# A change to a kernel

A Trainium2 kernel in raw Bass. Each change is traced through the code before it is run; then its result is given, and at the end why.

## The inputs

From the reference program:

~~~python
D_MODEL = 1024
BATCH = 1
SEQ = 512
DEPTH = 1
HEAD_DIM = 64
N_BRANCHES = 4
BRANCH_WIDTH = D_MODEL // 4
A_HEADS = BRANCH_WIDTH // HEAD_DIM
A_PATTERNS = ((128, 1), (512, 4), (2048, 16))
A_BLOCK = 128
B_HEADS = BRANCH_WIDTH // HEAD_DIM
B_LATENT = D_MODEL // 16
IDX_HEADS = 8
IDX_DIM = 32
TOPK_MAX = 256
TOPK_DIV = 4
Q_BLOCK = 128
C_HEADS = 4
C_KEY_DIM = 32
C_VAL_DIM = BRANCH_WIDTH // C_HEADS
C_GATE_RANK = 16
C_GATE_TAU = 16.0
C_CHUNK = 64
D_HEADS = 4
D_HEAD_SIZE = BRANCH_WIDTH // D_HEADS
D_DECAY_RANK = 16
D_ICLR_RANK = 16
D_GATE_RANK = 32
D_GN_EPS = 64e-5
D_IN_WIDTH = 3 * BRANCH_WIDTH + D_DECAY_RANK + D_ICLR_RANK + D_GATE_RANK
RPB_BUCKETS = 32
RPB_MAX_DIST = 2048
RPB_HEADS = A_HEADS + B_HEADS
MOE_GROUPS = 4
MOE_PER_GROUP = 8
MOE_EXPERTS = MOE_GROUPS * MOE_PER_GROUP
MOE_TOPK = 2
MOE_HIDDEN = 256
DN_ALPHA = (2 * DEPTH) ** 0.25
DN_BETA = (8 * DEPTH) ** -0.25
LN_EPS = 1e-5
IN_WIDTH = sum(w for _, w in IN_SPLITS)
DEPTH_2 = 2
GRID_W = 64
def setup_inputs(seed=0):
    out = dict(first_inputs(seed))
    for name, value in second_inputs(seed + 1).items():
        if name != "x":
            out[name + "_2"] = value
    return out
def setup_inputs(seed=0):
    import zlib
    import numpy as np
    out = dict(_drawn_inputs(seed))
    spreads = {}
    factors = {'b_kv_gain': 3.473,
     'c_norm_gain': 3.212,
     'd_w2': 3.517,
     'd_a0': 3.596,
     'd_k_k': 8.0,
     'd_k_a': 3.297,
     'd_gn_w': 4.162,
     'd_gn_b': 8.0,
     'router_g_bias': 6.278,
     'router_e_bias': 6.493,
     'norm_mem_g_2': 8.0,
     'ret_norm_g_2': 6.73,
     'pool_scale_2': 4.256,
     'na_q_norm_g_2': 8.0,
     'na_k_norm_g_2': 8.0,
     'na_rpb_2': 56.615,
     'mem_q_norm_g_2': 8.0,
     'mem_k_norm_g_2': 8.0,
     'norm_ffn_g_2': 2.965}
    for name, (base, spread) in spreads.items():
        noise = np.random.default_rng([zlib.crc32(name.encode()), seed]).standard_normal(out[name].shape)
        drawn = base * np.exp(spread * noise) if base else spread * noise
        out[name] = __import__('jax').numpy.asarray(drawn.astype(out[name].dtype))
    for name, factor in factors.items():
        out[name] = (out[name] * factor).astype(out[name].dtype)
    return out
~~~

## The kernel

This version passes the check below. Parts that the changes do not touch are left out, as marked.

~~~python
import math
from contextlib import ExitStack, contextmanager
import numpy as np
import concourse.bass as bass
from concourse import mybir
F32 = mybir.dt.float32
F32R = mybir.dt.float32r
ALU = mybir.AluOpType
ACT = mybir.ActivationFunctionType
AX = mybir.AxisListType
SEQ, D, FF, LAYERS, EXPERTS = 512, 1024, 2816, 2, 32
KT = D // 128
# ... lines 13 to 28 left out
_widths = dict(ident=128, ones=128, blk64=128, gla_mask=128, up_same=128, up_other=128, low_same=128, up=128,
# ... lines 30 to 35 left out
P1 = dict(ln_g=0, ln_b=16, kv_gain=32, a_bias=33, c_norm=34, mu=36, w0=43, a0=45, k_k=47, k_a=49, r_k=51, gn_w=53,
          gn_b=55)
P1_COLS = 57
P2 = dict(mix=0, mem=8, ffn=16, ret=24, pool=26, naq=28, nak=29, memq=30, memk=31, decay=32)
P2_COLS = 40
T1 = dict(aq=0, ak=2, bq=4, iq=6, ckv=8, ik=9, low=10, cq=11, ck=12, cg=13, dr=15, dk=17, dv=19)
T1_TILES = 21
T2 = dict(rq=0, rk=2, rg=4, pv=6, nq=8, nk=10, mq=12)
# ... lines 44 to 54 left out
class Stream:
# ... lines 56 to 86 left out
    def divide(self, pool):
        for c in range(self.n_split, self.to_split):
# ... lines 89 to 92 left out
            pool.tensor_tensor(self.hi[:, s, :], self.raw[:, s, :], self.zero[:, 0:1].to_broadcast([128, CHUNK]),
# ... lines 94 to 124 left out
def stage(k, *names, drained=False):
    nc = k.nc
    with ExitStack() as ctx:
        sems = [ctx.enter_context(nc.semaphore(n)) for n in names]
# ... lines 129 to 134 left out
def memory(k, **shapes):
    with ExitStack() as ctx:
        out = []
        for name, shape in shapes.items():
            dt = F32
            if shape[0] in ("r", "i"):
                dt, shape = (F32R if shape[0] == "r" else mybir.dt.int32), shape[1:]
            k.tensors += 1
            out.append(ctx.enter_context(k.nc.sbuf_tensor(f"{name}_{k.tensors}", [128, *shape], dt)))
        yield out[0] if len(out) == 1 else out
def const(k, name, rows=slice(0, 128)):
    return k.consts[rows, CONST[name]:CONST[name] + _widths[name]]
def split_start(k):
    names = ("zeroed", "consts_in", "x_in", "rounded_x", "split_x")
    def scalar(act, zeroed, consts_in, x_in, rounded_x, split_x):
        for t in range(KT):
            act.dma_start(k.res[:, t, :], k.dram["xT"][:, t, :]).then_inc(x_in, 16)
        act.dma_start(k.consts[:, :], k.dram["consts"]).then_inc(consts_in, 16)
        act.dma_start(k.par1[:, :], k.dram["params1"]).then_inc(consts_in, 16)
        act.dma_start(k.mats1[:, :], k.dram["mats1"]).then_inc(consts_in, 16)
        act.wait_ge(consts_in, 48)
    def gpsimd(pool, zeroed, *_):
        pool.wait_ge(zeroed, 1)
    def tensor(pe, t, zeroed, consts_in, x_in, rounded_x, split_x):
        pe.wait_ge(split_x, t + 1)
    def vector(dve, zeroed, consts_in, x_in, rounded_x, split_x):
        dve.memset(k.ws.zero[:, :], 0.0).then_inc(zeroed, 1)
        dve.memset(k.eps[:, 0:1], 1e-5).then_inc(zeroed, 1)
        dve.memset(k.eps[:, 1:2], 1e-6).then_inc(zeroed, 1)
        dve.memset(k.eps[:, 2:3], 64e-5).then_inc(zeroed, 1)
        dve.memset(k.eps[:, 3:4], 1.0).then_inc(zeroed, 1)
        dve.memset(k.eps[:, 4:5], 1e-5 / ALPHA ** 2).then_inc(zeroed, 1)
        for t in range(KT):
            if t == 0:
                dve.wait_ge(x_in, 16 * KT)
            dve.tensor_copy(k.xh[:, t, :], k.res[:, t, :]).then_inc(rounded_x, 1)
            dve.wait_ge(rounded_x, t + 1)
            dve.tensor_tensor(k.xl[:, t, :], k.res[:, t, :], k.xh[:, t, :].bitcast(F32), ALU.subtract).then_inc(
                split_x, 1)
    return names, dict(scalar=scalar, gpsimd=gpsimd, tensor=tensor, vector=vector)
def project(k, tiles, out, token_major, moving=None, n_moving=SEQ, first=None, aside=None):
    ws = k.ws
    moving = moving or (k.xh, k.xl)
    nt = n_moving // 128
    ws.plan(tiles * KT + sum(KT * w // 128 for _, w in token_major))
    first_names, first_run = first or ((), {})
    aside_names, aside_run = aside or ((), {})
    with stage(k, "product_ready", "product_copied", "rows_ready", "rows_copied", *first_names, *aside_names) as (
            block, product_ready, product_copied, rows_ready, rows_copied, *sems):
        first_sems, aside_sems = sems[:len(first_names)], sems[len(first_names):]
        @block.sync
        def _(sp):
            if "sync" in first_run:
                first_run["sync"](sp, *first_sems)
            if "loads" in aside_run:
                aside_run["loads"](sp, *aside_sems)
            ws.load(sp)
        @block.scalar
        def _(act):
            if "scalar" in first_run:
                first_run["scalar"](act, *first_sems)
            if "scalar" in aside_run:
                aside_run["scalar"](act, *aside_sems)
        @block.gpsimd
        def _(pool):
            if "gpsimd" in first_run:
                first_run["gpsimd"](pool, *first_sems)
            ws.divide(pool)
        @block.tensor
        def _(pe):
            if "tensor_start" in first_run:
                first_run["tensor_start"](pe, *first_sems)
            for j in range(tiles):
                if j >= 2:
                    pe.wait_ge(product_copied, j - 1)
                for t in range(KT):
                    if j == 0 and "tensor" in first_run:
                        first_run["tensor"](pe, t, *first_sems)
                    last = ws.product(pe, k.bank[j % 2][:, 0:n_moving],
                                      (moving[0][:, t, 0:n_moving], moving[1][:, t, 0:n_moving]), t == 0, t == KT - 1)
# ... lines 215 to 220 stand in the diff
                for t in range(KT):
                    still = [(moving[0][:, t, 128 * q:128 * q + 128], moving[1][:, t, 128 * q:128 * q + 128])
                             for q in range(nt)]
                    last = ws.product_tm(pe, [k.bank[4 + q][:, 0:width] for q in range(nt)], still, width // 128,
                                         t == 0, t == KT - 1)
                last.then_inc(rows_ready, 1)
        @block.vector
        def _(dve):
            if "vector" in first_run:
                first_run["vector"](dve, *first_sems)
            for j in range(tiles):
                dve.wait_ge(product_ready, j + 1)
                dve.tensor_copy(out[:, j, 0:n_moving], k.bank[j % 2][:, 0:n_moving]).then_inc(product_copied, 1)
                if j == tiles // 2 and "vector" in aside_run:
                    aside_run["vector"](dve, *aside_sems)
            for m, (rows, width) in enumerate(token_major):
                dve.wait_ge(rows_ready, m + 1)
                for q in range(nt):
                    last = dve.tensor_copy(rows[:, q, :], k.bank[4 + q][:, 0:width])
                last.then_inc(rows_copied, 1)
@contextmanager
def norm_buffers(k, n=SEQ, mean=False):
    with memory(k, nrm=((13 if mean else 4), n)) as b:
        yield b[:, 0:2, :], b[:, 0:3, :], b[:, 3, :], b[:, 4, :] if mean else None, b[:, 5:13, :] if mean else None
def norm_programs(k, src, gain, bias, eps, mean, buffers, hi=None, lo=None, out=None, n=SEQ, loads=()):
    ones = const(k, "ones")
    sq, y, rstd, mu, cent = buffers
    x = cent if mean else src
    names = ("summed", "mean_ready", "centred", "squared", "square_used", "log_ready", "rstd_ready", "norm_scaled",
             "norm_rounded", "tile_done", "norm_order", "loads_in")
    def sync(sp, summed, mean_ready, centred, squared, square_used, log_ready, rstd_ready, scaled,
             rounded, tile_done, order, loads_in):
        for dst, from_dram in loads:
            sp.dma_start(dst, from_dram).then_inc(loads_in, 16)
    def tensor_start(pe, summed, mean_ready, centred, squared, square_used, log_ready, rstd_ready, scaled,
                     rounded, tile_done, order, loads_in):
        if mean:
            for t in range(KT):
                last = pe.matmul(k.bank[0][:, 0:n], ones, src[:, t, :], start=t == 0, stop=t == KT - 1)
            last.then_inc(summed, 1)
        for t in range(KT):
            pe.wait_ge(squared, t + 1)
            pe.matmul(k.bank[1][:, 0:n], ones, sq[:, t % 2, :], start=t == 0, stop=t == KT - 1).then_inc(
                square_used, 1)
    def tensor(pe, t, summed, mean_ready, centred, squared, square_used, log_ready, rstd_ready, scaled,
               rounded, tile_done, order, loads_in):
        pe.wait_ge(tile_done, t + 1)
    def scalar(act, summed, mean_ready, centred, squared, square_used, log_ready, rstd_ready, scaled,
               rounded, tile_done, order, loads_in):
        for t in range(KT):
            if mean:
                act.wait_ge(centred, t + 1)
            if t >= 2:
                act.wait_ge(square_used, t - 1)
            act.activation(sq[:, t % 2, :], x[:, t, :], ACT.Square).then_inc(squared, 1)
        act.wait_ge(square_used, KT)
        act.activation(rstd, k.bank[1][:, 0:n], ACT.Ln, scale=1.0 / D, bias=eps).then_inc(log_ready, 1)
        act.wait_ge(log_ready, 1)
        act.activation(rstd, rstd, ACT.Exp, scale=-0.5).then_inc(rstd_ready, 1)
        if hi is not None:
            if loads:
                act.wait_ge(loads_in, 16 * len(loads))
            for t in range(KT):
                act.wait_ge(scaled, t + 1)
                act.activation(hi[:, t, :], y[:, t % 3, :], ACT.Identity, scale=gain(t),
                               bias=0.0 if bias is None else bias(t)).then_inc(rounded, 1)
    def vector(dve, summed, mean_ready, centred, squared, square_used, log_ready, rstd_ready, scaled,
               rounded, tile_done, order, loads_in):
        if mean:
            dve.wait_ge(summed, 1)
            dve.tensor_scalar(mu, k.bank[0][:, 0:n], 1.0 / D, None, ALU.mult).then_inc(mean_ready, 1)
            dve.wait_ge(mean_ready, 1)
            for t in range(KT):
                dve.tensor_tensor(cent[:, t, :], src[:, t, :], mu, ALU.subtract).then_inc(centred, 1)
        dve.wait_ge(rstd_ready, 1)
        if loads:
            dve.wait_ge(loads_in, 16 * len(loads))
        for i in range(KT + 1):
            if i < KT:
                if i >= 3:
                    dve.wait_ge(tile_done, i - 2)
                dve.tensor_tensor(y[:, i % 3, :], x[:, i, :], rstd, ALU.mult).then_inc(scaled, 1)
            t = i - 1
            if t < 0:
                continue
            dve.wait_ge(scaled, t + 1)
            if out is not None:
                last = dve.tensor_scalar(out[:, t, :], y[:, t % 3, :], gain(t), bias(t), ALU.mult, ALU.add)
                if hi is not None:
                    last.then_inc(order, 1)
                    dve.wait_ge(order, t + 1)
                    dve.wait_ge(rounded, t + 1)
                    last = dve.tensor_tensor(lo[:, t, :], out[:, t, :], hi[:, t, :].bitcast(F32), ALU.subtract)
            else:
                dve.wait_ge(rounded, t + 1)
                last = dve.scalar_tensor_tensor(lo[:, t, :], y[:, t % 3, :], gain(t), hi[:, t, :].bitcast(F32),
                                                ALU.mult, ALU.subtract)
            last.then_inc(tile_done, 1)
    return names, dict(sync=sync, tensor_start=tensor_start, tensor=tensor, scalar=scalar, vector=vector)
# ... lines 320 to 341 left out
def merge(k, scale_residual, x_dram=None):
    ws = k.ws
    with memory(k, yh=("r", KT, SEQ), yl=("r", KT, SEQ), mh=("r", KT, SEQ), ml=("r", KT, SEQ), sig=(2, SEQ),
# ... lines 345 to 428 left out
def attention(k, units, outs, strip_loads=(), strips_per=1):
# ... lines 430 to 436 left out
    with memory(k, att_p=(3, SEQ), att_t=(2, SEQ), att_s=(3, 4)) as (prob, probt, small), \
# ... lines 438 to 468 left out
                    last.then_inc(turned, 1)
                w = i - 3
                if w >= 0:
                    u = units[w]
                    pe.wait_ge(turned_copied, w + 1)
                    if u["pair"] >= 2:
                        pe.wait_ge(pair_copied, u["pair"] - 1)
                    nj = u["n"] // 128
                    for j in range(nj):
                        last = pe.matmul(pair_bank(u["pair"])[u["rows"], u["cols"]], u["values"][j],
                                         probt[:, w % 2, 128 * j:128 * j + 128], start=j == 0, stop=j == nj - 1)
                    last.then_inc(unit_done, 1)
        @block.scalar
        def _(act):
            for i in range(n_units + 2):
                if i < n_units:
                    u = units[i]
                    act.wait_ge(biased, i + 1)
                    act.activation(prob[:, i % 3, 0:u["n"]], prob[:, i % 3, 0:u["n"]], ACT.Exp,
                                   bias=small[:, i % 3, 0:1], accum_out=small[:, i % 3, 1:2]).then_inc(exp_ready, 1)
                v = i - 2
                if v >= 0:
                    n = units[v]["n"]
                    act.wait_ge(turned, v + 1)
                    if v >= 2:
                        act.wait_ge(unit_done, v - 1)
                    act.activation(probt[:, v % 2, 0:n], turn_bank(v)[:, 0:n], ACT.Copy).then_inc(turned_copied, 1)
        @block.vector
        def _(dve):
            step = Order(dve, order)
            waited = -1
            for i in range(n_units + 1):
                if i < n_units:
                    u = units[i]
                    p = prob[:, i % 3, 0:u["n"]]
                    dve.wait_ge(scores_ready, i + 1)
                    if i >= 3:
                        dve.wait_ge(turned, i - 2)
                    if u["strip"] is not None and u["strip"] != waited:
                        waited = u["strip"]
                        dve.wait_ge(strip_sem[waited % 2], 16 * (waited // 2 + 1))
                    s = score_bank(i)[:, 0:u["n"]]
                    if u["bias"] is None:
                        step(dve.tensor_scalar(p, s, u["scale"], None, ALU.mult))
                    else:
                        step(dve.scalar_tensor_tensor(p, s, u["scale"], u["bias"], ALU.mult, ALU.add))
                    if u["select"] is not None:
                        step(dve.tensor_tensor(p, p, u["select"], ALU.add))
                    dve.tensor_reduce(small[:, i % 3, 0:1], p, AX.X, ALU.max, negate=True).then_inc(biased, 1)
                v = i - 1
                if v >= 0:
                    b, n = v % 3, units[v]["n"]
                    dve.wait_ge(exp_ready, v + 1)
                    step(dve.reciprocal(small[:, b, 2:3], small[:, b, 1:2]))
                    dve.tensor_scalar(prob[:, b, 0:n], prob[:, b, 0:n], small[:, b, 2:3], None, ALU.mult).then_inc(
                        probs_ready, 1)
                    pair = units[v]["pair"]
                    if last_of_pair[pair] == v and pair >= 1:
                        dve.wait_ge(unit_done, last_of_pair[pair - 1] + 1)
                        dve.tensor_copy(outs[pair - 1], pair_bank(pair - 1)[:, :]).then_inc(pair_copied, 1)
            pair = units[-1]["pair"]
# ... lines 530 to 555 stand in the diff
    with memory(k, hn_sq=(2, SEQ), hn_r=(len(jobs), SEQ)) as (sq, r), \
            stage(k, "squared", "summed", "log_ready", "rstd_ready", "finished", "vector_order") as (
                block, squared, summed, log_ready, rstd_ready, finished, order):
        @block.tensor
        def _(pe):
            for i, n in enumerate(width):
                pe.wait_ge(squared, i + 1)
                pe.matmul(k.bank[i][:, 0:n], blk, sq[:, i % 2, 0:n], start=True, stop=True).then_inc(summed, 1)
        @block.scalar
        def _(act):
            for i, n in enumerate(width):
                if i >= 2:
                    act.wait_ge(summed, i - 1)
                act.activation(sq[:, i % 2, 0:n], jobs[i]["src"], ACT.Square).then_inc(squared, 1)
            for i, n in enumerate(width):
                act.wait_ge(summed, i + 1)
                act.activation(r[:, i, 0:n], k.bank[i][:, 0:n], ACT.Ln, scale=jobs[i]["scale"],
                               bias=jobs[i]["eps"]).then_inc(log_ready, 1)
            for i, n in enumerate(width):
                act.wait_ge(log_ready, i + 1)
                act.activation(r[:, i, 0:n], r[:, i, 0:n], ACT.Exp, scale=-0.5).then_inc(rstd_ready, 1)
        @block.vector
        def _(dve):
            step = Order(dve, order)
            for i, n in enumerate(width):
                dve.wait_ge(rstd_ready, i + 1)
                jobs[i]["finish"](dve, step, r[:, i, 0:n]).then_inc(finished, 1)
                dve.wait_ge(finished, i + 1)
def gained(src, gain):
    def finish(dve, step, rstd):
        step(dve.tensor_tensor(src, src, rstd, ALU.mult))
        return dve.tensor_scalar(src, src, gain, None, ALU.mult)
    return finish
def turn(k, jobs):
    with stage(k, "turned", "turned_copied") as (block, turned, turned_copied):
        @block.tensor
        def _(pe):
            for i, (_, srcs) in enumerate(jobs):
                if i >= 2:
                    pe.wait_ge(turned_copied, i - 1)
                for j, s in enumerate(srcs):
                    last = pe.transpose(k.bank[i % 2][:, 128 * j:128 * j + 128], s, const(k, "ident"))
                last.then_inc(turned, 1)
        @block.vector
        def _(dve):
            for i, (out, srcs) in enumerate(jobs):
                dve.wait_ge(turned, i + 1)
                dve.tensor_copy(out, k.bank[i % 2][:, 0:128 * len(srcs)]).then_inc(turned_copied, 1)
def select_keys(k, pj, lowt, select):
    heads, keep = 8, 128
    with memory(k, ix_rel=(4, SEQ), ix_score=(3, SEQ), ix_top=(3, 8)) as (rel, score, top), \
            stage(k, "score_ready", "rel_ready", "rel_used", "step_done") as (
                block, score_ready, rel_ready, rel_used, step_done):
        units = [(i, h) for h in range(heads) for i in (1, 2, 3)]
        @block.tensor
        def _(pe):
            for u, (i, h) in enumerate(units):
                if u >= 4:
                    pe.wait_ge(rel_ready, u - 3)
                rows = slice(32 * (h % 4), 32 * (h % 4) + 32)
# ... lines 616 to 628 left out
        def _(dve):
# ... lines 630 to 644 left out
            for n in range(2 * (keep // 8) + 3):
                for s, best, out in tiles:
                    if done >= 3:
                        dve.wait_ge(step_done, done - 2)
                    if n == 0:
                        last = dve.tensor_scalar(s, s, heads ** -0.5, None, ALU.mult)
# ... lines 651 to 661 left out
def mixers_ab(k, pj, av, bias_dram):
# ... lines 663 to 665 left out
    head_norm(k, [dict(src=kv, scale=1.0 / 64, eps=k.eps[:, 1:2], finish=gained(kv, g))])
    with memory(k, low_t=(4, 128), kv_t=(4, 128), strips=(2, STRIP)) as (lowt, kvt, strips):
# ... lines 668 to 672 left out
        units, loads = [], []
        for head in range(8):
            b, h = divmod(head, 4)
            rows = slice(64 * (h % 2), 64 * (h % 2) + 64)
            loads.append((strips[:, head % 2, :],
                          bass.AP(tensor=bias_dram.tensor, offset=128 * 1024 * head + 127,
                                  ap=[[1023, 128], [1, STRIP]])))
            for i in range(4):
# ... lines 681 to 688 left out
                units.append(dict(q=q, keys=keys, n=n, scale=0.125, strip=head, values=values, pair=2 * b + h // 2,
                                  bias=strips[:, head % 2, 384 - 128 * i:384 - 128 * i + n],
                                  select=select[:, i - 1, 0:n] if b and i else None, rows=rows, cols=tiles[i]))
        attention(k, units, [yb[:, 0, :], yb[:, 1, :], yb[:, 2, :], yb[:, 3, :]], strip_loads=loads)
# ... lines 693 to 712 left out
def mixer_c(k, pj, cv):
# ... lines 714 to 716 left out
    with memory(k, cum=(SEQ,), dec=(8,), e_tmp=(SEQ,), qd=(SEQ,), ki=(SEQ,), ku=(SEQ,), kut=(4, 128), att=(4, 4, 128),
                st=(8, 256)) as (cum, dec, tmp, qd, ki, ku, kut, att, st):
        with stage(k, "gate_ready", "abs_ready", "exp_ready", "log_ready", "cum_ready", "decays_ready",
# ... lines 720 to 738 left out
            def _(dve):
# ... lines 740 to 751 left out
                last = chunked(cum[:, :])[:, :, 63:64].to_broadcast([128, 8, 64])
# ... lines 753 to 761 left out
        with stage(k, "att_ready", "att_masked", "update_ready", "silu_ready", "states_ready", "out_ready",
# ... lines 763 to 796 left out
            def _(dve):
                step = Order(dve, order)
                heads = const(k, "gla_heads")
                for n in range(8):
                    dve.wait_ge(update_ready, 8)
                    upd = k.bank[update_bank(n)][:, update_cols(n)]
                    if n < 7:
                        step(dve.tensor_tensor(st[:, n + 1, :], upd, heads, ALU.mult))
# ... lines 805 to 807 left out
                mask = const(k, "gla_mask").rearrange("p (a t) -> p a t", a=1).to_broadcast([128, 4, 128])
# ... lines 809 to 821 left out
    head_norm(k, [dict(src=k.yb[:, 4 + p, :], scale=1.0 / 64, eps=k.eps[:, 1:2], finish=finish(p))
                  for p in range(2)])
def mixer_d(k, pj, av, cv):
# ... lines 825 to 838 left out
    with memory(k, tl=(SEQ,), zs=(2, 4)) as (tl, zs):
# ... lines 840 to 848 left out
        with stage(k, "inner_ready", "low_ready", "sigmoids_ready", "gates_copied", "vector_order") as (
                block, inner_ready, low_ready, sigmoids_ready, gates_copied, order):
            @block.scalar
            def _(act):
                act.activation(tl[0:16, :], low[0:16, :], ACT.Tanh).then_inc(inner_ready, 1)
                act.activation(tl[32:48, :], low[32:48, :], ACT.Copy).then_inc(inner_ready, 1)
# ... lines 855 to 882 left out
        with stage(k, "squared", "summed", "norm_ready", "exponent_ready", "exps_ready", "exps_used",
# ... lines 884 to 908 left out
            def _(dve):
# ... lines 910 to 918 left out
                for p in range(2):
# ... lines 920 to 924 left out
                    mid = tmp2[:, 0:4].rearrange("p (c t) -> p c t", t=1).to_broadcast([128, 4, 128])
# ... lines 926 to 968 left out
        head_norm(k, [dict(src=y[p], scale=1.0 / 64, eps=k.eps[:, 2:3], finish=finish(p)) for p in range(2)])
def delta_chunks(k, at, bt, kt, rt, vt, btt, ktt, zs, free):
    SETS, LAG = 15, 3
    four = lambda ap: ap.rearrange("p (h t) -> p h t", h=4)
    wide = lambda name, n: const(k, name).rearrange("p (a t) -> p a t", a=1).to_broadcast([128, n, 128])
    rows = [slice(64 * (h % 2), 64 * (h % 2) + 64) for h in range(4)]
# ... lines 975 to 981 left out
    before = lambda c, n: SETS * (c // 2) + n
    with memory(k, d_own=(9, SEQ), d_r=(2, 256), d_u=(2, 256), d_z=(2, 64)) as (own, rr_all, uu_all, z), \
# ... lines 984 to 987 left out
        for lane in range(2):
# ... lines 989 to 991 left out
            lanes.append(dict(ed=ed, el=el, md=md, nt=nt, bi=bi, ki=ki, s1=s1, s2=s2, s3=el, s4=md, s5=ed, pq=pq,
# ... lines 993 to 1156 left out
def moe(k, gain1, bias1, gain2, bias2):
# ... lines 1158 to 1168 left out
    with memory(k, raw=(3, CHUNK), work=(13 * SEQ,), gh=("r", 2, KT * ROWS), gl=("r", 2, KT * ROWS), xtm=(4, D),
# ... lines 1170 to 1368 left out
        def _(act):
            def rounds(c):
# ... lines 1371 to 1376 left out
                act.activation(g_hi[c % 4], g_raw[c % 4], ACT.Copy).then_inc(g_rounded, 1)
            def rows_back(n):
                act.wait_ge(rows_turned, n + 1)
                act.activation(xtm[:, n // 2, halves[n % 2]], k.bank[2 + n % 2][:, :], ACT.Copy).then_inc(rows_out, 1)
            def round_rows(b):
                for half in range(2):
# ... lines 1383 to 1385 left out
                    act.activation(gh[:, b % 2, halves[half]], k.bank[2 + half][:, :], ACT.Copy).then_inc(x_rounded, 1)
            def y_out_low(b):
# ... lines 1388 to 1390 left out
                act.activation(y_rows[b % 2][:, 0:SEQ], k.bank[4][:, :], ACT.Copy).then_inc(y_low, 1)
# ... lines 1392 to 1430 left out
        def _(dve):
# ... lines 1432 to 1435 left out
            bc = lambda ap, n: ap.to_broadcast([128, 4, n])
# ... lines 1437 to 1449 left out
            spread = pick[:, :, :].rearrange("p q (g a) -> p (q g) a", a=1).to_broadcast([128, 16, 8])
# ... lines 1451 to 1455 left out
            rank8 = const(k, "rank8").rearrange("p (a e) -> p a e", a=1).to_broadcast([128, 4, 32])
# ... lines 1457 to 1472 left out
            rk, ob, ex, turn, row, blk = (at[:, j, :] for j in range(6))
# ... lines 1474 to 1481 left out
            ends = upto.rearrange("p (b e) -> p b e", b=1).to_broadcast([128, OVERFLOW, 32])
            blocks = numbers[:, 0:OVERFLOW].rearrange("p (b e) -> p b e", e=1).to_broadcast([128, OVERFLOW, 32])
# ... lines 1484 to 1489 left out
            every = rank[:, :, :].rearrange("p (a q) e -> p a (q e)", a=1).to_broadcast([128, 2, 128])
# ... lines 1491 to 1493 left out
            for of, out in ((base, ob), (numbers[:, 0:32], ex)):
                step(dve.tensor_tensor(by_expert, by_pick,
                                       of.rearrange("p (a e) -> p a e", a=1).to_broadcast([128, 8, 32]), ALU.mult))
# ... lines 1497 to 1500 left out
            step(dve.scalar_tensor_tensor(row, turn, -float(ROWS), rk, ALU.mult, ALU.add))
# ... lines 1502 to 1505 left out
            spread8 = lambda ap, n: ap.rearrange("p (b e) -> p b e", e=1).to_broadcast([128, 8, n])
            first = lambda n: numbers[:, 0:n].rearrange("p (b e) -> p b e", b=1).to_broadcast([128, 8, n])
            dve.tensor_tensor(work[:, 3 * D:4 * D].rearrange("p (b e) -> p b e", e=128), first(128), spread8(row, 128),
# ... lines 1509 to 1566 left out
def retention(k, pj, rv):
    par = lambda n, j=0: k.par2[:, P2[n] + j:P2[n] + j + 1]
    rotate = const(k, "rotate")
    with memory(k, decays=(4, STRIP)) as decays:
        with memory(k, tabs=(2 * SEQ + 2 * STRIP,), rot_t=(SEQ,), lgam=(3, 8)) as (tabs, tmp, lgam):
# ... lines 1572 to 1617 left out
        with memory(k, wsc=(2, 4, SEQ)) as wsc:
# ... lines 1619 to 1664 left out
    head_norm(k, [dict(src=k.yb[:, p, :], scale=1.0 / 64, eps=k.eps[:, 1:2], finish=finish(p)) for p in range(2)])
def pooling(k, pj, loads):
    n = SEQ + 16
    with memory(k, padded=(2, n), sums=(2, n), share=(2, SEQ)) as (padded, sums, share):
        with stage(k, "counts_in", "loads_in", "vector_order") as (block, counts_in, loads_in, order):
            @block.sync
            def _(sp):
# ... lines 1672 to 1674 left out
                for dst, src in loads:
                    sp.dma_start(dst, src).then_inc(loads_in, 16)
                sp.wait_ge(loads_in, 16 * len(loads))
# ... lines 1678 to 1699 left out
def grid_bias(k, layer, bias_dram, tab, made):
    names = ("rows_in", "bias_ready", "bias_copied", "bias_stored")
    def loads(sp, rows_in, *_):
        sp.dma_start(made[64:96, :], k.dram["na_rows"]).then_inc(rows_in, 16)
        sp.dma_start(tab[64:96, :], k.dram["na_rpb"][layer, :, :]).then_inc(rows_in, 16)
    def scalar(act, rows_in, bias_ready, bias_copied, bias_stored):
        act.wait_ge(bias_copied, 8)
        act.dma_start(bias_dram, made[0:60, :]).then_inc(bias_stored, 16)
        act.wait_ge(bias_stored, 16)
    def tensor(pe, rows_in, bias_ready, bias_copied, bias_stored):
        pe.wait_ge(rows_in, 32)
        for j in range(8):
            if j >= 2:
                pe.wait_ge(bias_copied, j - 1)
            pe.matmul(k.bank[2 + j % 2][0:60, :], tab[64:96, :], made[64:96, 512 * j:512 * j + 512], start=True,
                      stop=True).then_inc(bias_ready, 1)
    def vector(dve, rows_in, bias_ready, bias_copied, bias_stored):
        for j in range(8):
            dve.wait_ge(bias_ready, j + 1)
            dve.tensor_copy(made[0:60, 512 * j:512 * j + 512], k.bank[2 + j % 2][0:60, :]).then_inc(bias_copied, 1)
    return names, dict(loads=loads, scalar=scalar, tensor=tensor, vector=vector)
def grid_bias_loads(bias, bias_dram):
    out = []
    for half in range(2):
        for h in range(4):
            src = bass.AP(tensor=bias_dram.tensor, offset=15 * 4096 * h, ap=[[64, 64], [4096, 15], [1, 64]])
            out.append((bias[64 * half:64 * half + 64, h, half:half + 15, :], src))
    return out
def layer(k, i, bias_dram):
    par = lambda n, j=0: k.par2[:, P2[n] + j:P2[n] + j + 1]
    eps = k.eps[:, 1:2]
    with memory(k, yb=(KT, SEQ)) as k.yb:
        with memory(k, pj2=(T2_TILES, SEQ), rv=(4, 256), nv=(4, 256), mk=(2, 256), mv=(2, 256)) as (
                pj, rv, nv, mk, mv):
            with memory(k, memt=(KT, 256)) as memt:
                with memory(k, tab=(60,), made=(4096,)) as (tab, made), norm_buffers(k) as buffers:
                    norm = norm_programs(k, k.res, lambda t: par("mix", t), None, eps, False, buffers, k.xh, k.xl,
                                         loads=[(k.par2[:, :], k.dram["params2"][i, :, :]),
                                                (k.mats2[:, :], k.dram["mats2"][i, :, :]),
                                                (memt[:, :, :], k.dram["memT"])])
                    project(k, T2_TILES, pj, [(rv, 256), (nv, 256)], first=norm,
                            aside=grid_bias(k, i, bias_dram, tab, made))
                with memory(k, memh=("r", KT, 256), meml=("r", KT, 256)) as (memh, meml), \
# ... lines 1743 to 1746 left out
            for name, gain in (("nq", "naq"), ("nk", "nak"), ("mq", "memq")):
                for p in range(2):
                    src = pj[:, T2[name] + p, :]
                    jobs.append(dict(src=src, scale=1.0 / 64, eps=eps, finish=gained(src, par(gain))))
            for p in range(2):
                jobs.append(dict(src=mk[:, p, :], scale=1.0 / 64, eps=eps, finish=gained(mk[:, p, :], par("memk"))))
            head_norm(k, jobs)
            retention(k, pj, rv)
            with memory(k, na_bias=(4, 16, 64)) as bias:
                pooling(k, pj, grid_bias_loads(bias, bias_dram))
                units = []
                for h in range(4):
                    rows = slice(64 * (h % 2), 64 * (h % 2) + 64)
                    for q in range(4):
                        cols = slice(128 * q, 128 * q + 128)
                        b = bias[:, h, 7 - 2 * q:15 - 2 * q, :].rearrange("p r c -> p (r c)")
                        units.append(dict(q=pj[rows, T2["nq"] + h // 2, cols], keys=pj[rows, T2["nk"] + h // 2, :],
                                          n=SEQ, scale=0.125, bias=b, select=None, strip=None, rows=rows, cols=cols,
                                          values=[nv[:, j, 64 * h:64 * h + 64] for j in range(4)], pair=h // 2))
                for h in range(4):
                    rows = slice(64 * (h % 2), 64 * (h % 2) + 64)
                    for q in range(4):
                        cols = slice(128 * q, 128 * q + 128)
                        units.append(dict(q=pj[rows, T2["mq"] + h // 2, cols], keys=mk[rows, h // 2, :], n=256,
# ... lines 1771 to 1775 left out
def feed_forward(k, gain, eps):
    ws = k.ws
    nf = FF // 128
    with memory(k, fh=("r", nf, SEQ), fl=("r", nf, SEQ), work=(3, SEQ)) as (fh, fl, work):
# ... lines 1780 to 1785 left out
            @block.sync
            def _(sp):
                ws.load(sp)
            @block.gpsimd
            def _(pool):
                ws.divide(pool)
            @block.tensor
            def _(pe):
                norm["tensor_start"](pe, *norm_sems)
                for j in range(nf):
                    if j >= 2:
                        pe.wait_ge(pair_read, j - 1)
                    for m, done in ((0, act_ready), (1, lin_ready)):
                        for t in range(KT):
                            if j == 0 and m == 0:
                                norm["tensor"](pe, t, *norm_sems)
                            last = ws.product(pe, k.bank[2 * (j % 2) + m][:, :], (k.xh[:, t, :], k.xl[:, t, :]),
                                              t == 0, t == KT - 1)
                        last.then_inc(done, 1)
            @block.scalar
            def _(act):
                norm["scalar"](act, *norm_sems)
                for j in range(nf):
                    act.wait_ge(act_ready, j + 1)
                    act.activation(silu[:, j % 2, :], k.bank[2 * (j % 2)][:, :], ACT.Silu).then_inc(silu_ready, 1)
            @block.vector
            def _(dve):
                norm["vector"](dve, *norm_sems)
                step = Order(dve, order)
                for j in range(nf):
                    dve.wait_ge(silu_ready, j + 1)
                    dve.wait_ge(lin_ready, j + 1)
                    dve.tensor_tensor(mid[:, 0, :], silu[:, j % 2, :], k.bank[2 * (j % 2) + 1][:, :],
                                      ALU.mult).then_inc(pair_read, 1)
                    dve.wait_ge(pair_read, j + 1)
                    step(dve.tensor_copy(fh[:, j, :], mid[:, 0, :]))
                    step(dve.tensor_tensor(fl[:, j, :], mid[:, 0, :], fh[:, j, :].bitcast(F32), ALU.subtract))
        add_product(k, nf, fh, fl, 1.0)
def store_out(k, c0):
    ws = k.ws
    end = c0 + LAYERS * LAYER_CHUNKS
    with stage(k, "stored") as (block, stored):
        @block.sync
        def _(sp):
            sp.dma_start(k.dram["outT"], k.res[:, :, :]).then_inc(stored, 16)
            sp.wait_ge(stored, 16)
            for c in (end + 1, end + 2):
                sp.wait_ge(ws.loaded[c % SLOTS], 16 * (c // SLOTS + 1))
def build(nc, dram):
    with ExitStack() as ctx:
        k = Kernel(nc, dram)
        k.bank = [ctx.enter_context(nc.psum_tensor(f"bank{b}", [128, 512], F32)) for b in range(8)]
        k.ws = Stream(nc, ctx, dram["weights"])
        k.ws.limit = FIRST_CHUNKS
        k.xh, k.xl, k.res, k.consts, k.par1, k.par2, k.mats1, k.mats2, k.eps = ctx.enter_context(memory(
            k, xh=("r", KT, SEQ), xl=("r", KT, SEQ), res=(KT, SEQ), consts=(CONSTS,), par1=(P1_COLS,),
            par2=(P2_COLS,), mats1=(548,), mats2=(256,), eps=(5,)))
        bias_dram = nc.dram_tensor("distance_bias", (8, 128, 1024), F32, kind="Internal").ap()
        k.rows_dram = nc.dram_tensor("token_rows", (SEQ, D), F32, kind="Internal").ap()
        k.picked_dram = nc.dram_tensor("picked_rows", (2 * SEQ, D), F32, kind="Internal").ap()
# ... lines 1846 to 1852 stand in the diff
                mixer_c(k, pj, cv)
                mixer_d(k, pj, av, cv)
            merge(k, ALPHA, k.dram["xT"])
        par = lambda n, j: k.par1[:, P1[n] + j:P1[n] + j + 1]
        moe(k, lambda t: par("ln_g", t), lambda t: par("ln_b", t), lambda t: par("ln_g", 8 + t),
            lambda t: par("ln_b", 8 + t))
        c0 = k.ws.blocks // 16
        with nc.Fori(0, LAYERS) as i:
            k.ws.turn = i * LAYER_CHUNKS
            layer(k, i, grid_dram)
            assert k.ws.blocks == 16 * (c0 + LAYER_CHUNKS)
        store_out(k, c0)
def fm_blocks(w):
    k, f = w.shape
    return w.reshape(k // 128, 128, f // 128, 128).transpose(2, 0, 1, 3).reshape(-1, 128, 128)
def tm_blocks(w):
    k, f = w.shape
    return w.reshape(k // 128, 128, f // 128, 128).transpose(0, 2, 1, 3).reshape(-1, 128, 128)
def merge_blocks(gate, branch):
    g = gate.reshape(8, 128, 4, 8, 128).transpose(3, 2, 0, 1, 4)
    b = branch.reshape(4, 2, 128, 8, 128).transpose(3, 0, 1, 2, 4)
    return np.concatenate([g, b], axis=2).reshape(-1, 128, 128)
def pair_blocks(a, b):
    x = fm_blocks(a).reshape(-1, 8, 128, 128)
    y = fm_blocks(b).reshape(-1, 8, 128, 128)
    return np.stack([x, y], axis=1).reshape(-1, 128, 128)
def weight_stream(v):
    w = v["w_in"][0]
    off = dict(aq=0, ak=256, av=512, bq=768, ckv=1024, iq=1088, ik=1344, iw=1376, cq=1384, ck=1512, cv=1640,
               ca=1896, cg=1912, dr=2168, dk=2424, dv=2680, dw=2936, da=2952, dg=2968, gate=3000)
    def cols(name, n):
        return w[:, off[name]:off[name] + n]
    low = np.zeros((D, 128), np.float32)
    low[:, 0:16] = cols("dw", 16)
    low[:, 32:48] = cols("da", 16)
    low[:, 64:96] = cols("dg", 32)
    low[:, 96:112] = cols("ca", 16)
    low[:, 112:120] = cols("iw", 8)
    fm = np.concatenate([cols("aq", 256), cols("ak", 256), cols("bq", 256), cols("iq", 256), cols("ckv", 64),
                         cols("ckv", 64)] + [cols("ik", 32)] * 4 + [low, cols("cq", 128), cols("ck", 128),
                         cols("cg", 256), cols("dr", 256), cols("dk", 256), cols("dv", 256)], axis=1)
    parts = [fm_blocks(fm), tm_blocks(cols("av", 256)), tm_blocks(cols("cv", 256)),
             merge_blocks(cols("gate", 4 * D), v["w_branch"][0]), fm_blocks(v["w_out"][0]),
             np.zeros((8, 128, 128), np.float32)]
    for e in range(EXPERTS):
        parts.append(tm_blocks(np.concatenate([v["moe_w_gate"][0, e], v["moe_w_up"][0, e]], axis=1)))
        parts.append(tm_blocks(v["moe_w_down"][0, e]))
    for l in range(LAYERS):
        w2 = v["w_in_2"][l]
        sec = [w2[:, 256 * n:256 * n + 256] for n in range(9)]
        rq, rk, rv, rg, pv, nq, nk, nv, mq = sec
        parts += [fm_blocks(np.concatenate([rq, rk, rg, pv, nq, nk, mq], axis=1)), tm_blocks(rv), tm_blocks(nv),
                  fm_blocks(v["w_mem_kv_2"][l][:, 0:256]), tm_blocks(v["w_mem_kv_2"][l][:, 256:512]),
                  merge_blocks(v["w_gate_2"][l], v["w_branch_2"][l]), fm_blocks(v["w_out_2"][l]),
                  pair_blocks(v["w_ffn_in_2"][l][:, 0:FF], v["w_ffn_in_2"][l][:, FF:2 * FF]),
                  fm_blocks(v["w_ffn_out_2"][l])]
    parts.append(np.zeros((16 * SPARE, 128, 128), np.float32))
    s = np.concatenate(parts, axis=0)
    assert s.shape[0] == 16 * (CHUNKS + SPARE)
    return np.ascontiguousarray(s.reshape(-1, 16, 128, 128).transpose(0, 2, 1, 3).reshape(-1, 128, CHUNK))
# ... lines 1913 to 1983 left out
def device_arrays(v):
# ... lines 1985 to 1993 left out
    tab = np.zeros((34, 8), f32)
    tab[0:32] = v["rpb_table"]
    tab[32, 0:4] = 1.0
    tab[33, 4:8] = 1.0
    a["rpb"] = tab
# ... lines 1999 to 2037 left out
def kernel(**inputs):
# ... lines 2039 to 2042 left out
    dram = {k: nc.dram_tensor(k, x.shape, F32, kind="ExternalInput").ap() for k, x in arrays.items()}
    dram["outT"] = nc.dram_tensor("outT", (128, 8, SEQ), F32, kind="ExternalOutput").ap()
# ... lines 2045 to 2048 left out
~~~

## The check

Each version is built for the chip and then run in the instruction-level simulator with its race detector on. The run must end, and the outputs must be finite and agree with the reference within bounds. A version can fail by a data race, a semaphore race, a deadlock, NaN or inf, wrong values, a read of memory that it has not written, or a refusal by the build. The simulator fills memory that was never written with NaN and refuses most reads of bytes that still belong to an earlier tile.

## Change 1, to the kernel above

~~~diff
--- before.py
+++ after.py
@@ -215,6 +215,8 @@
                 last.then_inc(product_ready, 1)
                 if j == tiles // 2 and "tensor" in aside_run:
                     aside_run["tensor"](pe, *aside_sems)
+                if 6 <= j < 14 and "tensor_heads" in aside_run:
+                    aside_run["tensor_heads"](pe, *aside_sems, heads=[j - 6])
             for m, (_, width) in enumerate(token_major):
                 if m:
                     pe.wait_ge(rows_copied, m)
@@ -530,26 +532,33 @@
             dve.wait_ge(unit_done, n_units)
             dve.tensor_copy(outs[pair], pair_bank(pair)[:, :]).then_inc(pair_copied, 1)
 def distance_bias(k, bias_dram, rows, tab, out):
-    names = ("rows_in", "bias_ready", "bias_copied", "bias_stored")
+    names = ("rows_in", "bias_ready", "bias_copied", "bias_even", "bias_odd")
     def loads(sp, rows_in, *_):
         sp.dma_start(rows[0:34, :], k.dram["dist_rows"]).then_inc(rows_in, 16)
         sp.dma_start(tab[0:34, :], k.dram["rpb"]).then_inc(rows_in, 16)
-    def scalar(act, rows_in, bias_ready, bias_copied, bias_stored):
-        act.wait_ge(bias_copied, 2)
+    def scalar(act, rows_in, bias_ready, bias_copied, bias_even, bias_odd):
+        stored = (bias_even, bias_odd)
         for h in range(8):
-            row = out[h:h + 1, :].rearrange("p (a x) -> p a x", a=1).to_broadcast([1, 128, 1024])
-            act.dma_start(bias_dram[h:h + 1, :, :], row).then_inc(bias_stored, 16)
-        act.wait_ge(bias_stored, 128)
-    def tensor(pe, rows_in, bias_ready, bias_copied, bias_stored):
-        pe.wait_ge(rows_in, 32)
-        for j in range(2):
-            pe.matmul(k.bank[2 + j][0:8, :], tab[0:34, :], rows[0:34, 512 * j:512 * j + 512], start=True,
-                      stop=True).then_inc(bias_ready, 1)
-    def vector(dve, rows_in, bias_ready, bias_copied, bias_stored):
-        for j in range(2):
-            dve.wait_ge(bias_ready, j + 1)
-            dve.tensor_copy(out[0:8, 512 * j:512 * j + 512], k.bank[2 + j][0:8, :]).then_inc(bias_copied, 1)
-    return names, dict(loads=loads, scalar=scalar, tensor=tensor, vector=vector)
+            for j in range(2):
+                act.wait_ge(bias_ready, 2 * h + j + 1)
+                if h >= 2 and j == 0:
+                    act.wait_ge(stored[h % 2], 16 * (h // 2))
+                act.activation(out[:, h % 2, 512 * j:512 * j + 512], k.bank[2 + j][:, :], ACT.Copy).then_inc(
+                    bias_copied, 1)
+            act.wait_ge(bias_copied, 2 * h + 2)
+            act.dma_start(bias_dram[h, :, :], out[:, h % 2, :]).then_inc(stored[h % 2], 16)
+        for s in stored:
+            act.wait_ge(s, 64)
+    def tensor(pe, rows_in, bias_ready, bias_copied, bias_even, bias_odd, heads):
+        if 0 in heads:
+            pe.wait_ge(rows_in, 32)
+        for h in heads:
+            for j in range(2):
+                if h:
+                    pe.wait_ge(bias_copied, 2 * h - 1 + j)
+                pe.matmul(k.bank[2 + j][:, :], tab[0:34, h:h + 1].to_broadcast([34, 128]),
+                          rows[0:34, 512 * j:512 * j + 512], start=True, stop=True).then_inc(bias_ready, 1)
+    return names, dict(loads=loads, scalar=scalar, tensor_heads=tensor)
 def head_norm(k, jobs):
     blk = const(k, "blk64")
     width = [job["src"].shape[-1] for job in jobs]
@@ -1846,7 +1855,7 @@
         grid_dram = nc.dram_tensor("grid_bias", (60, 4096), F32, kind="Internal").ap()
         with memory(k, yb=(KT, SEQ)) as k.yb:
             with memory(k, pj=(T1_TILES, SEQ), av=(4, 256), cv=(4, 256)) as (pj, av, cv):
-                with memory(k, rows=(1024,), tab=(8,), bias_rows=(1024,)) as (rows, tab, bias_rows):
+                with memory(k, rows=(1024,), tab=(8,), bias_rows=(2, 1024)) as (rows, tab, bias_rows):
                     project(k, T1_TILES, pj, [(av, 256), (cv, 256)], first=split_start(k),
                             aside=distance_bias(k, bias_dram, rows, tab, bias_rows))
                 mixers_ab(k, pj, av, bias_dram)
~~~

### Trace

1. The hunks in order.
 - In `project`, the PE loop gains a call to `aside_run["tensor_heads"]` for `6 <= j < 14` with `heads=[j - 6]`.
 - In `distance_bias`, `bias_stored` is replaced by `bias_even` and `bias_odd`. The copies out of banks 2 and 3 move from DVE to ACT. The matmul produces 128 rows per head from a broadcast column of `tab`. `out` is indexed `[:, h % 2, ...]`, and the stores are `[128, 1024]` plain copies on the ACT queue.
 - In `build`, `bias_rows` grows from `(1024,)` to `(2, 1024)`.

2. Do the call signatures match? `names` has five entries, so `aside_sems` has five. `loads(sp, rows_in, *_)` and the five-name `scalar` fit, and `tensor_heads(pe, *aside_sems, heads=[..])` fits `tensor(pe, ..., heads)`. The returned dict has no "tensor" or "vector" key, and both uses in `project` are guarded by `in aside_run`. `grid_bias` has no "tensor_heads" key, so the second layer type keeps its single call at `j == tiles // 2`. Its four names are unchanged.

3. Does every head run? `T1_TILES = 21`, so j = 6 to 13 all occur and give heads 0 to 7. That is 16 matmuls and 16 `bias_ready` increments. ACT's largest wait is h=7, j=1: `2 * 7 + 1 + 1 = 16`, which is met. The call sits after `last.then_inc(product_ready, 1)` and the function has its own locals, so `last` in `project` is not disturbed.

4. Are banks 2 and 3 free during this stage? Products use `k.bank[j % 2]`, banks 0 and 1. The token-major part uses `k.bank[4 + q]`, banks 4 to 7. `split_start` names no bank. Only the aside touches 2 and 3.

5. PE overwriting a bank while ACT reads it. Matmul (h, j) must follow the copy of (h-1, j), which is copy number 2(h-1)+j+1 = 2h-1+j. The code says `pe.wait_ge(bias_copied, 2 * h - 1 + j)`.
 - h=0: no wait, the banks are fresh in this stage.
 - h=1: waits 1 then 2. h=4: waits 7 then 8. h=7: waits 13 then 14.
 
 ACT is strict FIFO and increments on completion, so the count identifies the copies. While ACT reads bank 2, PE may write bank 3. The Trainium skill (PSUM) makes collisions a matter of bank and quadrant, so different banks are clean. The reverse direction, ACT reading before the write is finished, is held by `act.wait_ge(bias_ready, 2 * h + j + 1)`, attached to the matmul itself.

6. Reuse of `out[:, h % 2, :]` against the store that reads it. At h=2, j=0: `act.wait_ge(stored[0], 16)`, after one DMA on that semaphore. At h=3: `stored[1]` 16. At h=6: `stored[0]` 48, three DMAs (h=0,2,4). At h=7: `stored[1]` 48. The j=1 half follows in ACT's program order behind that wait. Each parity semaphore has at most one DMA in flight, because the next DMA of that parity is issued only after this wait. So the skill's warning about two in-flight DMAs sharing one semaphore does not apply. Each gets four increments of 16, and the final `act.wait_ge(s, 64)` is exact.

7. Does the store read finished data? Issue on the ACT queue alone would not order it behind the activation. `act.wait_ge(bias_copied, 2 * h + 2)` stands between them: 2 at h=0, 16 at h=7. Only ACT increments this semaphore, so both halves have landed.

8. Can a cycle form? PE at j=7 waits for ACT's copy of head 0. ACT waits for `bias_ready`, which PE gave at j=6, and before it only for `consts_in` 48, from its own DMAs. At h=2 ACT waits for its own store of head 0, a DMA that depends on nothing else. PE at h=3 waits for copies of head 2, which come after that store. DVE only waits for `product_ready`, incremented before the aside. SP issues the aside's loads before `ws.load`, so `rows_in` 32 arrives whatever the stream does. The interior of `Stream` is left out, but no count of its chunks depends on the aside. No cycle appears.

9. Operand legality of the new matmul. Stationary `tab[0:34, h:h + 1].to_broadcast([34, 128])` is 34 partitions by 128 columns with step 0; moving is `[34, 512]`; output is 128 by 512 fp32, exactly one 2 KiB bank. Both operands start at partition 0 with K=34, and both are F32. Partitions come from dim 0, and later dims are element steps, so step 0 is an ordinary access pattern. The fast-weight-load step range in the skill includes 0 and does not concern fp32 anyway. `tab` and `rows` rows 0 to 33 are written by the two loads awaited at head 0; columns h up to 7 fit `tab=(8,)`.

10. Values. Every output partition m gets sum over r of tab[r, h] · rows[r, x], the old `out[h, x]`. `start=True` on each matmul overwrites rather than adds. ACT Copy of fp32 from PSUM is a plain copy. The DMA writes partition p to `bias_dram[h, p, :]`, so all 128 rows are equal, as the old broadcast made them. The reader's offset `128 * 1024 * head + 127` with step 1023 sees the same DRAM contents. The source is now `[128, 1024]` on both sides, a matching shape with 4 KiB contiguous runs.

11. Does the DRAM read come after the writes? The strips are loaded in `attention`, a later stage. ACT holds this stage open until both semaphores reach 64, and that wait is the last thing in its program. The body of `stage` is left out, but full completion is awaited inside it. The same wait covers releasing `bias_rows`, while `rows` and `tab` were last read by matmuls whose `bias_ready` ACT awaited.

12. Space. `rows`, `tab` and `bias_rows` now hold 4096 + 32 + 8192 = 12320 bytes per partition inside the `pj` scope. In the same scope `mixer_c` allocates five 2 KiB arrays, `kut` 2 KiB, `att` 8 KiB and `st` 8 KiB, above 28 KiB. The peak there is larger, so 4 KiB more here cannot set the limit. Semaphores: 4 + 5 + 5 = 14 in this stage, fewer than the 20 of the layer's norm stage.

13. Weighing. No fault was met. The riskiest new access is the ACT rewrite of `out[:, h % 2, :]` under an outgoing store, closed by `act.wait_ge(stored[h % 2], 16 * (h // 2))`; next is the PE rewrite of banks 2 and 3, closed by `2 * h - 1 + j`. The remaining doubt is a builder objection to the step-0 stationary operand, for which no rule is printed. The forecast is that the version passes.

Verdict before the run: it passes the check (chance of passing: 91 in 100).

### Result

The version passed the check. It also gave the right result on a Trainium2 chip.

## Why change 1 passed

A near version failed with a semaphore race:

~~~text
SemaphoreRace: Activation (I-112) waits for semaphore $117 bias_stored >= 16, which can be met by Activation (I-103) (incremented it to 16) and also by Activation (I-109) (incremented it to 32): on hardware the wait may pass after either.
~~~

From that version to this one:

~~~diff
--- before.py
+++ after.py
@@ -533,20 +533,22 @@
             dve.tensor_copy(outs[pair], pair_bank(pair)[:, :]).then_inc(pair_copied, 1)
 def distance_bias(k, bias_dram, rows, tab, out):
-    names = ("rows_in", "bias_ready", "bias_copied", "bias_stored")
+    names = ("rows_in", "bias_ready", "bias_copied", "bias_even", "bias_odd")
     def loads(sp, rows_in, *_):
         sp.dma_start(rows[0:34, :], k.dram["dist_rows"]).then_inc(rows_in, 16)
         sp.dma_start(tab[0:34, :], k.dram["rpb"]).then_inc(rows_in, 16)
-    def scalar(act, rows_in, bias_ready, bias_copied, bias_stored):
+    def scalar(act, rows_in, bias_ready, bias_copied, bias_even, bias_odd):
+        stored = (bias_even, bias_odd)
         for h in range(8):
             for j in range(2):
                 act.wait_ge(bias_ready, 2 * h + j + 1)
                 if h >= 2 and j == 0:
-                    act.wait_ge(bias_stored, 16 * (h - 1))
+                    act.wait_ge(stored[h % 2], 16 * (h // 2))
                 act.activation(out[:, h % 2, 512 * j:512 * j + 512], k.bank[2 + j][:, :], ACT.Copy).then_inc(
                     bias_copied, 1)
             act.wait_ge(bias_copied, 2 * h + 2)
-            act.dma_start(bias_dram[h, :, :], out[:, h % 2, :]).then_inc(bias_stored, 16)
-        act.wait_ge(bias_stored, 128)
-    def tensor(pe, rows_in, bias_ready, bias_copied, bias_stored, heads):
+            act.dma_start(bias_dram[h, :, :], out[:, h % 2, :]).then_inc(stored[h % 2], 16)
+        for s in stored:
+            act.wait_ge(s, 64)
+    def tensor(pe, rows_in, bias_ready, bias_copied, bias_even, bias_odd, heads):
         if 0 in heads:
             pe.wait_ge(rows_in, 32)
~~~

The easiest place to break was the reuse of `out[:, h % 2, :]` while an earlier store may still be reading it. At h=2 ACT overwrites slot 0, so it needs head 0's store to be complete, while head 1's store may still be in flight.

The near version waited with `act.wait_ge(bias_stored, 16 * (h - 1))`, which is 16 at h=2, on one semaphore raised by both stores. The message says the wait for 16 can be met by I-103 (to 16) and by I-109 (to 32). These are likely the stores of heads 0 and 1, with I-112 the wait at h=2. The Trainium skill (DMA) gives the chip's side: engines finish independently, so two DMAs in flight on one semaphore can fill the count before the first has landed. The near version's effect on a chip is not run.

Here `.then_inc(stored[h % 2], 16)` separates the parities. `act.wait_ge(stored[h % 2], 16 * (h // 2))` waits for 16 at h=2 and 3, 32 at h=4 and 5, and 48 at h=6 and 7. Each time that is the full count of every store issued on that semaphore, so only one DMA per semaphore is ever in flight. The end waits for 64, four stores each. The deciding rule is in the message, and the skill page supports it.

The trace in hindsight. The forecast was right. Step 6 decided it: it recounted the parity waits (16, 16, 48, 48 at h=2, 3, 6, 7) and named the danger of two DMAs in flight on one semaphore.

Step 8 has a false phrase: "DVE only waits for `product_ready`". DVE also waits for `x_in`, `rounded_x` and, after the tiles, `rows_ready`. PE raises `rows_ready` after the head calls. No cycle follows, because no aside instruction waits on DVE in that stretch.

Step 8 partly rests on the left-out `Stream` interior, and step 11 on the left-out `stage` body. The result settles the doubt of steps 9 and 13 about the step-0 stationary operand: it built, and it gave the right result on the chip.

To carry over. When stores from a two-slot buffer overlap, check whether a wait for an earlier store's count can also be met by a later store in flight on the same semaphore. With one semaphore per slot, check that each wait equals the full count issued on it so far, or that every increment issued beyond it is ordered after the increments it counts.
